# A change to a kernel

A Trainium2 kernel in Tile. Each change is traced through the code before it is run; then its result is given, and at the end why.

## The inputs

From the reference program:

~~~python
D_MODEL = 2048
BATCH = 1
SEQ = 256
DEPTH = 1
CHUNK = 64
N_HEADS_M = 4
HEAD_DIM_M = 256
D_M = N_HEADS_M * HEAD_DIM_M
N_HEADS_SB = 8
HEAD_DIM_SB = 128
D_SB = N_HEADS_SB * HEAD_DIM_SB
CONV_W = 4
D_FF = 5632
D_PLE = 256
Q_BLOCK = 128
ALPHA = (2.0 * DEPTH) ** 0.25
BETA = (8.0 * DEPTH) ** -0.25
LN_EPS = 1e-5
NEG_BIG = -1e30
F_BIAS_LO = 3.0
F_BIAS_HI = 6.0
IN_COLS = 4 * D_M + 2 * N_HEADS_M + 3 * D_SB + 2 * D_MODEL
kernel_name = "hybrid_mlstm_stickbreaking_macaron_deepnorm"
_drawn_inputs = setup_inputs
def setup_inputs(seed: int = 0) -> dict:
    key = jax.random.key(seed)
    ks = jax.random.split(key, 24)
    f32 = jnp.float32
    def nrm(k, shape, scale):
        return jax.random.normal(k, shape, f32) * scale
    col_scale = jnp.concatenate([
        jnp.ones((2 * D_M,), f32), jnp.full((D_M,), BETA, f32),
        jnp.ones((D_M + 2 * N_HEADS_M + 2 * D_SB,), f32), jnp.full((D_SB,), BETA, f32),
        jnp.ones((2 * D_MODEL,), f32)])
    f_bias = jnp.linspace(F_BIAS_LO, F_BIAS_HI, N_HEADS_M, dtype=f32)
    b_gates_m = jnp.concatenate([nrm(ks[5], (DEPTH, N_HEADS_M), 0.1),
                                 f_bias[None, :] + nrm(ks[6], (DEPTH, N_HEADS_M), 0.1)], axis=-1)
    return {
        "x": nrm(ks[0], (BATCH, SEQ, D_MODEL), 1.0),
        "p": nrm(ks[1], (DEPTH, BATCH, SEQ, D_PLE), 1.0),
        "ffn1_w1": nrm(ks[2], (DEPTH, D_MODEL, D_FF), D_MODEL ** -0.5),
        "ffn1_w3": nrm(ks[3], (DEPTH, D_MODEL, D_FF), D_MODEL ** -0.5),
        "ffn1_w2": nrm(ks[4], (DEPTH, D_FF, D_MODEL), BETA * D_FF ** -0.5),
        "ln1_g": 1.0 + nrm(ks[7], (DEPTH, D_MODEL), 0.02),
        "ln1_b": nrm(ks[8], (DEPTH, D_MODEL), 0.02),
        "w_in": nrm(ks[9], (DEPTH, D_MODEL, IN_COLS), D_MODEL ** -0.5) * col_scale,
        "b_gates_m": b_gates_m,
        "conv_m": nrm(ks[10], (DEPTH, CONV_W, 2 * D_M), CONV_W ** -0.5),
        "norm_m": 1.0 + nrm(ks[11], (DEPTH, D_M), 0.02),
        "w_up_m": nrm(ks[12], (DEPTH, D_M, D_MODEL), BETA * D_M ** -0.5),
        "w_up_sb": nrm(ks[13], (DEPTH, D_SB, D_MODEL), BETA * D_SB ** -0.5),
        "w_out": nrm(ks[14], (DEPTH, D_MODEL, D_MODEL), BETA * D_MODEL ** -0.5),
        "ln2_g": 1.0 + nrm(ks[15], (DEPTH, D_MODEL), 0.02),
        "ln2_b": nrm(ks[16], (DEPTH, D_MODEL), 0.02),
        "ffn2_w1": nrm(ks[17], (DEPTH, D_MODEL, D_FF), D_MODEL ** -0.5),
        "ffn2_w3": nrm(ks[18], (DEPTH, D_MODEL, D_FF), D_MODEL ** -0.5),
        "ffn2_w2": nrm(ks[19], (DEPTH, D_FF, D_MODEL), BETA * D_FF ** -0.5),
        "ln3_g": 1.0 + nrm(ks[20], (DEPTH, D_MODEL), 0.02),
        "ln3_b": nrm(ks[21], (DEPTH, D_MODEL), 0.02),
        "w_ple_gate": nrm(ks[22], (DEPTH, D_MODEL, D_MODEL), D_MODEL ** -0.5),
        "w_ple_proj": nrm(ks[23], (DEPTH, D_PLE, D_MODEL), D_PLE ** -0.5),
    }
def setup_inputs(seed=0):
    import zlib
    import numpy as np
    out = dict(_drawn_inputs(seed))
    spreads = {}
    factors = {'ln1_g': 3.088,
     'ln1_b': 2.885,
     'norm_m': 8.0,
     'ln2_g': 3.022,
     'ln2_b': 3.196,
     'ln3_g': 3.201,
     'ln3_b': 3.073}
    for name, (base, spread) in spreads.items():
        noise = np.random.default_rng([zlib.crc32(name.encode()), seed]).standard_normal(out[name].shape)
        drawn = base * np.exp(spread * noise) if base else spread * noise
        out[name] = jnp.asarray(drawn.astype(out[name].dtype))
    for name, factor in factors.items():
        out[name] = (out[name] * factor).astype(out[name].dtype)
    return out
~~~

## The kernel

This version passes the check below. Parts that the changes do not touch are left out, as marked.

~~~python
import heapq
from contextlib import ExitStack
import concourse.bass as bass
import concourse.tile as tile
from concourse import mybir
from concourse._compat import with_exitstack
F32 = mybir.dt.float32
F32R = mybir.dt.float32r
ACT = mybir.ActivationFunctionType
ALU = mybir.AluOpType
P = 128
S = 256
TT = S // P
D = 2048
FF = 5632
HM, DM = 4, 256
HS, DS = 8, 128
PLE = 256
ALPHA = 2.0 ** 0.25
EPS = 1e-5
COL = 512
PAGES = 51
TEMP_BUFS = 6
SEED_AHEAD = 5
HELD = {"ffn": (12, 6), "mix": (6, 6), "woven": (10, 6), "wide": (12, 6)}
RAW_EDGE, SPLIT_EDGE = 4, 11
EDGE = 6
SB_GROUPS = ((8, 9, 2, 3), (10, 11, 4, 5), (12, 13, 6, 7), (14, 15))
AHEAD = 3
PSUM_BUFS = 8
SKEW = 6
HEAD = 2
LAG = 12
TURNED = 30
WARM = 5
WARM2 = 6
TURN_GAP = 3.4
BANK_GAP = 3.0
STICK_GAP = 12.0
GATED_GAP = 16.0
DELAY = {
    "away": 5.0, "sig": 5.0, "form": 10.0, "form_step": 8.0, "ln_turn": 3.6, "ln_step": 2.1, "gb": 14.0, "h": 8.0, "silu": 6.0, "late": 9.0, "last": 5.0, "rest": 0.0, "mt": 3.2,
    "sbt": 4.6, "g0": 3.0, "g1": 4.0, "g2": 12.0, "cv0": 1.0, "cv1": 5.0, "cv2": 1.3,
    "m0": 4.0, "m1": 4.0, "m2": 2.0, "m3": 4.6, "m4": 4.6, "sa": 1.4, "s0": 6.5, "s1a": 4.0, "s1": 4.5, "s2": 3.0, "s3": 5.0, "s4": 5.5,
}
class Sched:
    def __init__(self):
        self.now = 0.0
        self.heap = []
        self.count = 0
        self.slots = []
    def spawn(self, gen, delay=0.0):
        self.count += 1
        heapq.heappush(self.heap, (self.now + delay, self.count, gen))
    def slot(self, delay, gap):
        due = self.now + delay
        for t in sorted(self.slots):
            if abs(t - due) < gap - 1e-9:
                due = t + gap
        self.slots = [t for t in self.slots if t > self.now - gap] + [due]
        return due - self.now
    def spaced(self, gen, delay, gap):
        self.spawn(gen, self.slot(delay, gap))
    def step(self):
        due, _, gen = heapq.heappop(self.heap)
        try:
            delay = next(gen)
        except StopIteration:
            return
        self.count += 1
        heapq.heappush(self.heap, (max(due, self.now) + delay, self.count, gen))
    def run(self):
        while self.heap and self.heap[0][0] <= self.now + 1e-9:
            self.step()
    def until(self, ready):
        while not ready():
            assert self.heap, "nothing left to run"
            self.step()
class ActT:
    def __init__(self, alloc, forms=None, later=False):
        self.alloc, self.soon = alloc, forms is not None and not later
        self.forms, self.whole = forms, {}
        self.tiles = {}
        self.left = {}
    def get(self, c, tt):
        if (c, tt) not in self.tiles:
            self.tiles[c, tt] = self.alloc()
            self.left[c, tt] = 4
        return self.tiles[c, tt]
    def mark(self, c, tt, n):
        self.left[c, tt] -= n
    def ready(self, c, tt):
        return self.left.get((c, tt)) == 0
def columns(name):
    if name != "w_in":
        return None
    sq, gates = 4 * DM * HM + 2 * HM, 4 * DM * HM
    out = [((c, COL),) for c in range(0, gates, COL)] + [((gates, 2 * HM + 2 * DS),)]
    for heads in SB_GROUPS:
        out.append(tuple((sq + h * DS, 2 * DS) for h in heads[::2]))
    return out + [((c, COL),) for c in range(sq + 2 * HS * DS, sq + 3 * HS * DS + 2 * D, COL)]
def laid_out(a, groups):
    import numpy as np
    rows, cols = a.shape
    parts = []
    for ranges in groups or [((c, COL),) for c in range(0, cols, COL)]:
        b = np.concatenate([a[:, c:c + n] for c, n in ranges], axis=1)
        parts.append(b.reshape(rows // (2 * P), 2, P, -1).transpose(0, 2, 1, 3).ravel())
    return np.concatenate(parts)
class Laid:
    def __init__(self, flat, rows, groups, cols=0):
        self.flat, self.at = flat, {}
        at = 0
        for ranges in groups or [((c, COL),) for c in range(0, cols, COL)]:
            n = sum(k for _, k in ranges)
            self.at[ranges] = at, n
            at += rows * n
    def page(self, r, col0, cols):
        at, n = self.at[tuple(col0) if isinstance(col0, list) else ((col0, cols),)]
        assert n == cols and r % (2 * P) == 0
        at += r * n
        return self.flat[at:at + 2 * P * n].rearrange("(p k c) -> p k c", k=2, c=n)
def whole(page):
    return page.rearrange("p k c -> p (k c)")
class Raw:
    def __init__(self, src, cols):
        self.src, self.cols, self.tile, self.early = src, cols, None, False
class Weight:
    def __init__(self, raw, loads, frees, make=None, after=None):
        self.raw, self.loads, self.frees, self.make, self.after = raw, loads, frees, make, after
        self.cols, self.uses, self.index, self.made, self.soon = raw.cols, 0, None, False, []
        self.by_load, self.needs = False, []
class Unit:
    def __init__(self, tile, tt, acc, act, chunk, sub, start, stop, done):
        self.tile, self.cols, self.tt, self.acc = tile, tile.cols, tt, acc
        self.act, self.chunk, self.sub = act, chunk, sub
        self.start, self.stop, self.done, self.onto, self.seed, self.closes = start, stop, done, False, None, True
        tile.uses += 1
class Boundary:
    pass
class Mode:
    def __init__(self, name):
        self.name = name
def weave(main, side):
    n = sum(u.cols for u in main if isinstance(u, Unit))
    out, at, seen = [], 0, 0
    for u in main:
        out.append(u)
        if isinstance(u, Unit):
            seen += u.cols
            while at < len(side) and at * n < seen * len(side):
                out.append(side[at])
                at += 1
    return out
def flat(pairs):
    return [u for p in pairs for u in p]
def skewed(pairs):
    return [p[0] for p in pairs] + [p[1] for p in pairs]
@with_exitstack
def kernel_body(
    ctx: ExitStack,
    tc: tile.TileContext,
    x, ffn1_w1, ffn1_w3, ffn1_w2, ln1_g, ln1_b, w_in, b_gates_m,
    w_up_m, w_up_sb, w_out, ln2_g, ln2_b, ffn2_w1, ffn2_w3, ffn2_w2, ln3_g, ln3_b,
    w_ple_gate, w_ple_proj, x_t, p_t, conv_t, gb1, gb2, gb3, out,
):
    nc = tc.nc
# ... lines 168 to 173 left out
    page_pool = ctx.enter_context(tc.tile_pool(name="page", bufs=PAGES))
    consts = ctx.enter_context(tc.tile_pool(name="consts", bufs=1))
    dram_pool = ctx.enter_context(tc.tile_pool(name="dram", bufs=1, space=bass.MemoryType.DRAM))
    temp_pool = ctx.enter_context(tc.tile_pool(name="temp", bufs=TEMP_BUFS))
    small = ctx.enter_context(tc.tile_pool(name="small", bufs=4))
    ps_pool = ctx.enter_context(tc.tile_pool(name="ps", bufs=PSUM_BUFS, space=bass.MemoryType.PSUM))
# ... lines 180 to 182 left out
    def temp():
        sched.until(lambda: temps[0] < TEMP_BUFS)
        temps[0] += 1
        return temp_pool.tile([P, COL], F32, name="temp", tag="temp")
    def drop(n=1):
        temps[0] -= n
    def bank(delay):
        return sched.slot(delay, BANK_GAP)
    def misc(shape):
        return ps_pool.tile(shape, F32, name="ms", tag="ps")
    def big(shape=(P, 1024)):
        return page_pool.tile(list(shape), F32, name="big", tag="page")
    def act_tile():
        return page_pool.tile([P, 2, 4, P], F32R, name="actT", tag="page")
# ... lines 197 to 199 left out
    def use_table(func):
        if func in tables and tables[func] != table[0]:
            table[0] = tables[func]
            nc.scalar.preload_act_table_set(table[0])
    def activate(out, in_, func, **kw):
        use_table(func)
        nc.scalar.activation(out, in_, func, **kw)
    ones = consts.tile([P, P], F32, name="ones")
    nc.vector.memset(ones[:], 1.0)
    ident = consts.tile([P, P], F32, name="ident")
    nc.gpsimd.affine_select(ident[:], ones[:], pattern=[[-1, P]], compare_op=ALU.is_equal,
                            fill=0.0, base=0, channel_multiplier=1)
    eps = consts.tile([P, 1], F32, name="eps")
    nc.vector.memset(eps[:], EPS)
    res = {}
    def xres(t, c0, n=COL):
        return res[t, c0 // 1024][:, c0 % 1024:c0 % 1024 + n]
    def load_x(c, ts):
        if c not in xT.whole:
            xT.whole[c] = big()
        n = slice(ts.start * COL, ts.stop * COL)
        at = c * P * 2 * COL + ts.start * P * COL
        nc.sync.dma_start(out=xT.whole[c][:, n], in_=x_t[at:at + len(ts) * P * COL].rearrange("(q n) -> q n", q=P))
    rows = {}
    def load_rows():
        for k in range(2):
            for t in range(TT):
                rows[t, k] = big()
                nc.sync.dma_start(out=rows[t, k][:], in_=x[t * P:(t + 1) * P, k * 1024:(k + 1) * 1024])
    away = dram_pool.tile([S, D], F32, name="away")
    def put_away(t, k):
        nc.sync.dma_start(out=away[t * P:(t + 1) * P, k * 1024:(k + 1) * 1024], in_=res.pop((t, k))[:])
        return
        yield
    def bring_back():
        for k in range(2):
            for t in range(TT):
                res[t, k] = big()
                nc.sync.dma_start(out=res[t, k][:], in_=away[t * P:(t + 1) * P, k * 1024:(k + 1) * 1024])
    tri = consts.tile([P, P], F32R, name="tri")
# ... lines 240 to 242 left out
    def make_tri():
        nc.scalar.copy(tri[:], lower)
        drop()
    bound = consts.tile([P, 1 + P], F32, name="bound")
# ... lines 247 to 249 left out
    def split_psum(hi, lo, ps):
        nc.scalar.copy(hi, ps)
        nc.vector.tensor_tensor(out=lo, in0=ps, in1=hi, op=ALU.subtract)
    def turn_four(ps, src):
        for k in range(4):
            nc.tensor.matmul(ps[:, k], src[:, k * P:(k + 1) * P], ident[:], is_transpose=True,
                             start=k == 0, stop=k == 3, skip_group_check=True)
    def transposed(src, act, c, t):
        ps = misc([P, 4, P])
        turn_four(ps, src)
        dst = act.get(c, t)
        whole = src[:, 0:COL].rearrange("q (k s) -> q k s", s=P)
        nc.scalar.copy(whole, ps[:])
        split_psum(dst[:, 0], dst[:, 1], whole)
        act.mark(c, t, 4)
# ... lines 265 to 279 left out
    def forms_later(act, c):
        act.whole[c] = big()
        for t in range(TT):
            hi, lo = (act.tiles[c, t][:, k].rearrange("q k s -> q (k s)") for k in range(2))
            nc.vector.tensor_tensor(out=act.whole[c][:, t * COL:(t + 1) * COL], in0=hi, in1=lo, op=ALU.add)
        yield 4.0
        yield from form_turn(act, c)
    def rows_of(w, r, col0, cols):
        return Raw(w.page(r, col0, cols), cols)
    def plain(raw):
        return Weight(raw, [raw], [raw])
    def group(w, rows, col0, cols, act, done, seed=None):
        accs = [{} for _ in range(TT)]
        pairs = []
        for i, r in enumerate(rows):
            tile = plain(rows_of(w, r, col0, cols))
            pairs.append([Unit(tile, t, accs[t], act, r // COL, r % COL // P,
                               i == 0, i == len(rows) - 1, done) for t in range(TT)])
            for u in pairs[-1]:
                u.onto = seed is not None
                u.seed = seed if i == 0 else None
        return pairs
    def seven(wa, ca, wb, cb, rows, cols, act, done, loaded, classical=()):
# ... lines 303 to 305 left out
        def unit(m, i, tile, src, half, sub):
            onto = m in (2, 4)
            u = Unit(tile, half, accs[m], src, i, sub, i == quads[0] and not onto,
                     i == quads[-1] and not (onto and classical), lambda ps, t, m=m: done(m, ps))
            u.onto, u.closes = onto, m not in ((1, 7, 3, 5) if classical else (1, 7))
            return u
        def plus(out, a, b):
            def make():
                nc.vector.tensor_tensor(out=out.tile[:, :, :cols], in0=a.tile[:, :, :cols], in1=b.tile[:, :, :cols],
                                        op=ALU.add)
            return make
        def plus_load(out, src):
            def make():
                nc.gpsimd.dma_start(out=whole(out.tile[:]), in_=whole(src), accum_op=ALU.add)
            return make
        one, rest, twos, fours, then = [], [], [], [], []
        for i in quads:
# ... lines 323 to 325 left out
            if i in loaded[0]:
                m5 = Weight(b11, [], [], plus_load(b11, b12.src), m1)
                m5.by_load = True
                m1.soon.append(m5)
            else:
                m5 = Weight(b11, [b12], [], plus(b11, b11, b12), m1)
            if i in loaded[1]:
                assert i in loaded[0]
                m7 = Weight(b12, [b12], [b12], plus_load(b12, b22.src), m1)
                m7.by_load = b12.early = True
                (m6 if i != quads[0] else m1).soon.append(m7)
            else:
                m7 = Weight(b12, [b12, b22] if i in loaded[0] else [b22], [b12], plus(b12, b12, b22),
                            m1 if i in loaded[0] else m5)
            m6 = Weight(b11, [b22] if i in loaded[1] else [], [], plus(b11, b11, b22), m5)
            m2 = Weight(b21, [b21], [])
            m4 = Weight(b11, [], [b11, b21], plus(b11, b11, b21), m6)
# ... lines 343 to 348 left out
        for i in range(len(quads) + 1):
            then += twos[i:i + 1] + (fours[i - 1:i] if i else [])
        for w, c, banks in ((wa, ca, (2, 4)), (wb, cb, (3, 5))):
            for i in classical:
# ... lines 353 to 363 left out
    def in_line(pairs):
        out = []
        for head, first, then in pairs:
            at = max(len(out) - 4, 0)
            out = out[:at] + head + out[at:] + first + then
        return out
    def both7(w, ca, cb, act, dest, ready, loaded):
        r, held = {}, {}
        def put(k, t, a, b, op):
            nc.vector.tensor_tensor(out=r[k, t], in0=a, in1=b, op=op)
        def rest():
            z = r[1, 1] = dest(1, 1)
            nc.vector.scalar_tensor_tensor(out=z, in0=held[7], scalar=-1.0, in1=r[1, 0],
                                           op0=ALU.mult, op1=ALU.subtract)
            nc.vector.tensor_tensor(out=held[7], in0=held[7], in1=r[0, 1], op=ALU.add)
            ready(1, 1)
            return
            yield
        def done(m, ps):
            held[m] = ps
            if m == 1:
                r[0, 1] = dest(0, 1)
                nc.scalar.copy(r[0, 1], ps)
            elif m == 2:
                r[0, 0] = dest(0, 0)
                nc.scalar.copy(r[0, 0], ps)
                ready(0, 0)
            elif m == 6:
                r[1, 0] = dest(1, 0)
                put(0, 1, ps, r[0, 1], ALU.add)
                put(1, 0, held[5], r[0, 1], ALU.add)
                sched.spawn(rest(), DELAY["rest"])
            elif m == 4:
                nc.scalar.copy(r[0, 1], ps)
                ready(0, 1)
            elif m == 3:
                sched.until(lambda: (1, 1) in r)
                put(1, 0, ps, r[1, 0], ALU.subtract)
                ready(1, 0)
        return seven(w, ca, w, cb, D, COL, act, done, loaded)
    program = []
    def mode(name):
        program.append(Mode(name))
    def boundary(name):
        program.append(Boundary())
        mode(name)
    class Norm:
        def __init__(self, g, b, gb, act, wait, away=None):
            self.gb_in = gb
            self.g_in, self.b_in, self.act, self.wait, self.away = g, b, act, wait, away
            self.whole, self.scaled = set(), set()
            self.stats, self.half = {}, {}
        def load(self):
            use_table(ACT.Sqrt)
            self.g = [big(), big()]
            self.gb = small.tile([P, 32], F32, name="gbT", tag="gbT", bufs=2)
            nc.sync.dma_start(out=self.gb[:], in_=self.gb_in)
            for k in range(2):
                ks = slice(k * 1024, (k + 1) * 1024)
                nc.sync.dma_start(out=self.g[k][:], in_=self.g_in[ks].partition_broadcast(P))
        def chunk(self, t, c):
            if t not in self.stats:
                self.stats[t] = small.tile([P, 4, 6], F32, name="stats", tag="stats", bufs=2)
            nc.vector.bn_stats(out=self.stats[t][:, c], in_=xres(t, c * COL))
            if c == 3:
                sched.spawn(self.finish(t))
        def finish(self, t):
            mv = small.tile([P, 2], F32, name="mv", tag="mv")
            nc.vector.bn_aggr(out=mv[:], in_=self.stats[t][:])
            rstd = small.tile([P, 1], F32, name="rstd", tag="rstd")
# ... lines 434 to 442 left out
        def turn(self, t, c):
# ... lines 444 to 446 left out
            if act.soon:
                if c not in act.whole:
                    act.whole[c] = big()
                whole = act.whole[c][:, t * COL:(t + 1) * COL]
            else:
                whole = temp()[:]
            whole = whole.rearrange("q (k s) -> q k s", s=P)
# ... lines 454 to 475 left out
                self.whole.update([(t, c), (t, c ^ 1)])
                if self.away:
                    sched.spawn(self.away(t, k), DELAY["away"])
            return
            yield
    def ffn(w1, w3, w2, act, norm, skew=True, ahead=(), before=None):
        fresh = before is None
        n = FF // COL
        hT = ActT(act_tile)
        def turn(src, c, t):
            transposed(src, hT, c, t)
            drop()
            return
            yield
        def up(c):
            s = {}
            def gate(ps, t):
                s[t] = temp()
                activate(s[t][:], ps, ACT.Silu)
            def hidden(ps, t):
                nc.vector.tensor_tensor(out=s[t][:], in0=ps, in1=s[t][:], op=ALU.mult)
                sched.spaced(turn(s[t], c, t), DELAY["h"] + 2.0 * t, TURN_GAP)
            return group(w1, range(0, D, 2 * P), c * COL, COL, act, gate), group(w3, range(0, D, 2 * P), c * COL, COL, act, hidden)
        def up7(c):
            r, held = {}, {}
            def both(out, a, b, op):
                nc.vector.tensor_tensor(out=out, in0=a, in1=b, op=op)
            def done(m, ps):
                held[m] = ps
                if m == 1:
                    r["u"] = temp()
                    nc.scalar.copy(r["u"][:], ps)
                elif m == 2:
                    r["g0"] = temp()
                    activate(r["g0"][:], ps, ACT.Silu)
                elif m == 6:
                    u, v, z = r["u"], temp(), temp()
                    both(u[:], ps, u[:], ALU.add)
                    both(v[:], held[5], u[:], ALU.add)
                    r["v"], r["z"] = v, z
                    sched.spawn(rest(), DELAY["rest"])
                elif m == 4:
                    activate(r["u"][:], ps, ACT.Silu)
                    sched.spawn(late(r["u"], r["v"], r["z"], r["g0"]), DELAY["late" if c < n - 1 else "last"])
                elif m == 3:
                    sched.until(lambda: "rest" in r)
                    both(r["v"][:], ps, r["v"][:], ALU.subtract)
            def rest():
                both(r["z"][:], held[7], r["v"][:], ALU.add)
                both(held[7], held[7], r["u"][:], ALU.add)
                r["rest"] = True
                return
                yield
            def late(u, v, z, g0):
                both(v[:], v[:], g0[:], ALU.mult)
                nc.vector.scalar_tensor_tensor(out=z[:], in0=z[:], scalar=-1.0, in1=u[:], op0=ALU.mult, op1=ALU.mult)
                drop(2)
                sched.spaced(turn(v, c, 0), DELAY["h"], TURN_GAP)
                sched.spaced(turn(z, c, 1), DELAY["h"] + 2.0, TURN_GAP)
                return
                yield
            return seven(w1, c * COL, w3, c * COL, D, COL, act, done, (range(c == 1, 4), range(1, 4)))
        def up74(c, classical):
            r, held = {}, {}
            def both(out, a, b, op):
                nc.vector.tensor_tensor(out=out, in0=a, in1=b, op=op)
            def done(m, ps):
                held[m] = ps
                if m == 1:
                    r["u"] = temp()
                    nc.scalar.copy(r["u"][:], ps)
                elif m == 6:
                    r["v"] = temp()
                    both(r["u"][:], ps, r["u"][:], ALU.add)
                    both(r["v"][:], held[5], r["u"][:], ALU.add)
                    nc.vector.scalar_tensor_tensor(out=held[5], in0=held[7], scalar=-1.0, in1=r["v"][:],
                                                   op0=ALU.mult, op1=ALU.subtract)
                    both(held[7], held[7], r["u"][:], ALU.add)
                    drop()
                elif m == 3:
                    both(ps, ps, r["v"][:], ALU.subtract)
                    drop()
                elif m in (-2, -4):
                    r[m] = temp()
                    activate(r[m][:], ps, ACT.Silu)
                elif m in (-3, -5):
                    x = r[m + 1]
                    both(x[:], ps, x[:], ALU.mult)
                    sched.spaced(turn(x, c, int(m == -5)), DELAY["h"] + 2.0 * (m == -5), TURN_GAP)
            return seven(w1, c * COL, w3, c * COL, D, COL, act, done, (range(1, 4), range(1, 4)), classical)
        def down(*chunks):
            pairs = []
            for g in range(D // COL):
                def put(ps, t, g=g):
                    if fresh and 0 in chunks:
                        if (t, g // 2) not in res:
                            res[t, g // 2] = big()
                        nc.scalar.copy(xres(t, g * COL), ps)
                    elif fresh and n - 2 in chunks:
                        nc.vector.scalar_tensor_tensor(out=xres(t, g * COL), in0=rows[t, g // 2][:, g % 2 * COL:(g % 2 + 1) * COL],
                                                       scalar=2.0 * ALPHA, in1=ps, op0=ALU.mult, op1=ALU.add)
                    elif n - 1 in chunks:
                        activate(xres(t, g * COL), ps, ACT.Copy, scale=0.5)
                        norm.chunk(t, g)
                    else:
                        nc.scalar.copy(xres(t, g * COL), ps)
                def seed(ps, t, g=g):
                    if 0 in chunks:
                        assert (t, g) in before.whole
                        activate(ps, xres(t, g * COL), ACT.Copy, scale=2.0 * ALPHA)
                    else:
                        nc.scalar.copy(ps, xres(t, g * COL))
                pairs += group(w2, [c * COL + r for c in chunks for r in (0, 2 * P)], g * COL, COL, hT, put,
                               None if fresh and 0 in chunks else seed)
            return pairs
        gate, hidden = up(0)
        program.extend((skewed(gate[:SKEW]) if skew else flat(gate[:SKEW])) + flat(gate[SKEW:]))
        side = in_line([up74(1, (2, 3))] + [up7(c) for c in range(2, n)])
        program.extend(flat(hidden)[:HEAD])
        program.extend(weave(flat(hidden)[HEAD:], side[:24]) + side[24:TURNED])
        main, side = flat(down(0)), side[TURNED:]
        for c in range(1, n - 2, 2):
            at = 56 + (LAG - TURNED) * (c == 1)
            program.extend(weave(main, side[:at]))
            main, side = flat(down(c, c + 1)), side[at:]
        program.extend(weave(main, side))
        if fresh:
            program.append(load_rows)
        program.append(norm.load)
        program.extend(ahead)
        tail = down(9) + down(10)
        program.extend(flat(tail[:-SKEW]) + skewed(tail[-SKEW:]))
        boundary("mix")
    xT = ActT(act_tile, ActT(act_tile))
    def start(c, t):
        dst = xT.get(c, t)
        split_psum(dst[:, 0], dst[:, 1],
                   xT.whole[c][:, t * COL:(t + 1) * COL].rearrange("q (k s) -> q k s", s=P))
        xT.mark(c, t, 4)
        if t == TT - 1:
            sched.spawn(form_turn(xT, c), DELAY["form"] + DELAY["form_step"] * c)
        return
        yield
    x1T = ActT(act_tile, ActT(act_tile), True)
    norm1 = Norm(ln1_g[0], ln1_b[0], gb1, x1T, (24.0, 3.0), put_away)
    ffn(*ffn1, xT, norm1, skew=False, ahead=[lambda: mixer_setup()])
    st = {}
    flags = set()
    def mixer_setup():
        st["sel"] = big()[0:HM, 0:HM * P].rearrange("q (h s) -> q h s", s=P)
        nc.vector.memset(st["sel"], 1.0)
        nc.gpsimd.affine_select(st["sel"], st["sel"], pattern=[[-1, HM], [0, P]], compare_op=ALU.is_equal,
                                fill=0.0, base=0, channel_multiplier=1)
        st["cw"] = small.tile([P, 72], F32, name="cw", bufs=1)
        nc.sync.dma_start(out=st["cw"][:], in_=conv_t)
        st["bi"] = small.tile([HM, 1], F32, name="bi", bufs=1)
        st["bf"] = small.tile([HM, 1], F32, name="bf", bufs=1)
        bg = b_gates_m[0].rearrange("(a h) -> a h", h=HM)
        nc.sync.dma_start(out=st["bi"][:], in_=bg[0].rearrange("(h o) -> h o", o=1))
        nc.sync.dma_start(out=st["bf"][:], in_=bg[1].rearrange("(h o) -> h o", o=1))
    def wait(*names):
        while not all(f in flags for f in names):
            yield 0.6
    sq0 = 2 * DM * HM + 2 * DM * HM + 2 * HM
    def sb_columns(ps, t, heads):
        n = len(heads) * DS
        stage = temp()
        nc.scalar.copy(stage[:, :n], ps[:, :n])
        sched.spaced(sb_turn(t, stage, heads), DELAY["sbt"], BANK_GAP)
    def sv_dest(k, t):
        if ("sv", t) not in st:
            st["sv", t] = big()
        return st["sv", t][:, k * COL:(k + 1) * COL]
    def sv_ready(k, t):
        flags.update(("sv", t, 4 * k + h) for h in range(4))
    def sb_turn(t, stage, heads):
        ps = misc([P, 4, P])
        for k in range(len(heads)):
            nc.tensor.transpose(ps[:, k], stage[:, k * P:(k + 1) * P], ident[:])
        for k in range(0, len(heads), 2):
            name, h = ("sq", "sk")[heads[k] // 8], heads[k] % 8
            if (name, "T", h // 4) not in st:
                st[name, "T", h // 4] = big().rearrange("q (h s) -> q h s", s=S)
            nc.scalar.copy(st[name, "T", h // 4][:, h % 4:h % 4 + 2, t * P:(t + 1) * P], ps[:, k:k + 2])
            flags.update([(name, t, h), (name, t, h + 1)])
        drop()
        return
        yield
    stage_g = {}
    def gates_done(ps, t):
        stage_g[t] = small.tile([P, 2 * HM], F32, name="gst", tag="gst", bufs=2)
        nc.scalar.copy(stage_g[t][:], ps[:, 0:2 * HM])
        sb_columns(ps[:, 2 * HM:], t, (0, 1))
        if t == TT - 1:
            sched.spawn(gates(), DELAY["g0"])
    def gates():
        ps = misc([HM, 2, S])
        for k in range(2):
            for t in range(TT):
                nc.tensor.transpose(ps[:, k, t * P:(t + 1) * P], stage_g[t][:, k * HM:(k + 1) * HM], ident[:])
        rows = big()
        ig, zf, sp, zero = (rows[0:HM, k * S:(k + 1) * S] for k in range(4))
        nc.vector.memset(zero, 0.0)
        nc.vector.tensor_scalar(out=ig, in0=ps[:, 0], scalar1=st["bi"][:, 0:1], scalar2=None, op0=ALU.add)
        nc.vector.tensor_scalar(out=zf, in0=ps[:, 1], scalar1=st["bf"][:, 0:1], scalar2=None, op0=ALU.add)
        yield DELAY["g0"]
        activate(sp, zf, ACT.Abs)
        activate(sp, sp, ACT.Exp, scale=-1.0)
        activate(sp, sp, ACT.Ln, bias=ones[0:HM, 0:1])
        yield DELAY["g1"]
        nc.vector.scalar_tensor_tensor(out=zf, in0=zf, scalar=0.0, in1=sp, op0=ALU.min, op1=ALU.subtract)
        nc.vector.tensor_tensor_scan(out=sp, data0=ones[0:HM, 0:1].broadcast_to([HM, S]), data1=zf,
                                     initial=0.0, op0=ALU.mult, op1=ALU.add)
        nc.vector.tensor_tensor(out=ig, in0=ig, in1=sp, op=ALU.subtract)
        nc.vector.tensor_tensor_scan(out=zf, data0=zero, data1=ig,
                                     initial=-3.0e38, op0=ALU.add, op1=ALU.max)
        nc.vector.tensor_tensor(out=sp, in0=sp, in1=zf, op=ALU.add)
        st["M"] = zf
        yield DELAY["g2"]
        ps = misc([P, 2, TT, HM])
        for k, src in enumerate((ig, sp)):
            for t in range(TT):
                nc.tensor.transpose(ps[:, k, t], src[:, t * P:(t + 1) * P], ident[0:HM, 0:HM])
        st["a"] = small.tile([P, TT, HM], F32, name="aT", bufs=1)
        st["em"] = small.tile([P, TT, HM], F32, name="em", bufs=1)
        nc.vector.tensor_copy(out=st["a"][:], in_=ps[:, 0])
        yield DELAY["g0"]
        activate(st["em"][:], ps[:, 1], ACT.Exp, scale=-1.0)
        flags.add("gates")
    def qk_done(which, g):
        stage = {}
        def done(ps, t):
            stage[t] = temp()
            nc.scalar.copy(stage[t][:], ps)
            if t == TT - 1:
                sched.spawn(conv(which, g, stage), DELAY["cv0"])
        return done
    def conv(which, g, stage):
        for e in range(2):
            h = 2 * g + e
# ... lines 716 to 720 left out
            if ("qk", h) not in st:
                st["qk", h] = page_pool.tile([P, 2, 2, S], F32, name="qk", tag="page")
            acc = temp().rearrange("q (k s) -> q k s", s=S)
            def w(j, k):
                b = j * 16 + 8 * which + 2 * h + k
                return st["cw"][:, b:b + 1]
# ... lines 727 to 739 left out
    def v_done(g):
        def done(ps, t):
            st["v", t, g] = big()[:, 0:2 * (DM + 1)].rearrange("q (h d) -> q h d", d=DM + 1)
            nc.scalar.copy(st["v", t, g][:, :, DM:], ones[:, 0:2].rearrange("q (h d) -> q h d", d=1))
            nc.scalar.copy(st["v", t, g][:, :, 0:DM], ps.rearrange("q (h d) -> q h d", d=DM))
            flags.add(("v", t, g))
        return done
    def mo_dest(k, t):
        if ("mo", t) not in st:
            st["mo", t] = big()
        return st["mo", t][:, k * COL:(k + 1) * COL]
    def sigmoids(parts):
        for a, flag in parts:
            activate(a, a, ACT.Sigmoid)
            flags.add(flag)
        return
        yield
    def in_two(tile, flag):
        have = []
        def ready(k, t):
            have.append((tile(t)[:, k * COL:(k + 1) * COL], flag(k, t)))
            if len(have) % 2 == 0:
                sched.spawn(sigmoids(have[-2:]), DELAY["sig"])
        return ready
    mo_ready = in_two(lambda t: st["mo", t], lambda k, t: ("mo", t, k))
    ymT, ysbT = ActT(act_tile), ActT(act_tile)
    def diag(tl):
        return tl[:, 0:512].rearrange("q (a s) -> q a s", s=S)[:, :, 0:P]
    def causal(tl, strict):
        b = bound[:, 1 - strict:1 - strict + P].rearrange("q (a s) -> q a s", a=1).broadcast_to([P, 2, P])
        nc.vector.tensor_tensor(out=diag(tl), in0=diag(tl), in1=b, op=ALU.min)
    ym_away = dram_pool.tile([2 * TT * P, 2 * 4 * P], F32, name="ymaway")
    def ym_rows(c, t):
        r = (c * TT + t) * P
        return ym_away[r:r + P, :].rearrange("p (k a q) -> p k a q", k=2, a=4)
    def put_ym_away(c, t):
        nc.sync.dma_start(out=ym_rows(c, t), in_=ymT.tiles.pop((c, t))[:].bitcast(F32))
        return
        yield
    def bring_ym_back(units):
        def one(c, t):
            ymT.tiles[c, t] = act_tile()
            nc.sync.dma_start(out=ymT.tiles[c, t][:].bitcast(F32), in_=ym_rows(c, t))
        out = []
        for i in range(0, len(units), 4):
            out += [lambda i=i: one(i // 8, i // 4 % 2)] + units[i:i + 4] if i < 16 else units[i:i + 4]
        return out
    def mlstm(h):
# ... lines 788 to 806 left out
        mv = small.tile([P, TT, 2], F32, name="hmv", tag="hmv")
        r = small.tile([P, TT], F32, name="hr", tag="hr")
        den = small.tile([P, TT], F32, name="den", tag="den", bufs=2)
# ... lines 810 to 812 left out
        for t in range(TT):
# ... lines 814 to 818 left out
            nc.scalar.copy(den[:, t:t + 1], ps[:, DM:])
            yield DELAY["m2"] if t else bank(DELAY["m2"])
        nc.vector.tensor_scalar(out=r[:], in0=den[:], scalar1=-1.0, scalar2=None, op0=ALU.mult)
        nc.vector.tensor_tensor(out=r[:], in0=den[:], in1=r[:], op=ALU.max)
# ... lines 823 to 829 left out
        for t in range(TT):
            stats = small.tile([P, 6], F32, name="hst", tag="hst")
            nc.vector.bn_stats(out=stats[:], in_=hs[:, t])
            nc.vector.bn_aggr(out=mv[:, t], in_=stats[:])
        rstd = small.tile([P, TT, 1], F32, name="hrs", tag="hrs")
# ... lines 835 to 878 left out
        n = slice(0, 3 * P)
        activate(z[:, n], ps[:], ACT.Copy, scale=DS ** -0.5)
        activate(sp[:, n], ps[:], ACT.Abs, scale=DS ** -0.5)
        yield DELAY["sa"]
        activate(sp[:, n], sp[:, n], ACT.Exp, scale=-1.0)
        activate(sp[:, n], sp[:, n], ACT.Ln, bias=ones[:, 0:1])
        yield DELAY["s0"]
        nc.vector.scalar_tensor_tensor(out=sp[:, n], in0=z[:, n], scalar=0.0, in1=sp[:, n], op0=ALU.max, op1=ALU.add)
        causal(sp, 1)
        yield DELAY["s1a"]
        halves = act_tile()
        hi, lo = (halves[:, k].rearrange("q a s -> q (a s)") for k in range(2))
        nc.scalar.copy(hi[:, n], sp[:, n])
        nc.vector.tensor_tensor(out=lo[:, n], in0=sp[:, n], in1=hi[:, n], op=ALU.subtract)
        yield bank(DELAY["s1"])
        ps = misc([P, 3 * P])
        nc.tensor.matmul(ps[:], tri[:], hi[:, n], start=True, stop=False)
        nc.tensor.matmul(ps[:], tri[:], lo[:, n], start=False, stop=False)
        nc.tensor.matmul(ps[:, P:2 * P], ones[:], sp[:, 2 * P:3 * P], start=False, stop=True)
        nc.vector.tensor_tensor(out=z[:, n], in0=z[:, n], in1=ps[:], op=ALU.subtract)
        drop()
        yield DELAY["s2"]
        activate(z[:, n], z[:, n], ACT.Exp)
        yield DELAY["s3"]
        causal(z, 1)
        yield bank(DELAY["s4"])
        ps = misc([P, S])
        for s in range(2):
            nc.tensor.matmul(ps[:, P * s:], st["sv", s][:, h * DS:(h + 1) * DS], z[:, 256 * s:256 + P * s],
                             start=(s == 0), stop=(s == 1))
        parts = [(ysbT.get(h // 4, t)[:, :, h % 4], ps[:, t * P:(t + 1) * P]) for t in range(TT)]
        for dst, src in parts:
            nc.scalar.copy(dst[:, 0], src)
        for dst, src in parts:
            nc.vector.tensor_tensor(out=dst[:, 1], in0=src, in1=dst[:, 0], op=ALU.subtract)
        for t in range(TT):
            ysbT.mark(h // 4, t, 1)
        drop()
    def in_sequence(gens):
        for g in gens:
            yield from g
    head = group(w_in, range(0, D, 2 * P), 0, COL, x1T, qk_done(0, 0))
    program.extend(skewed(head[:SKEW]) + flat(head[SKEW:]))
    program.extend(flat(group(w_in, range(0, D, 2 * P), 4096, 2 * HM + 2 * DS, x1T, gates_done)))
    for which, g in ((0, 1), (1, 0), (1, 1)):
        program.extend(flat(group(w_in, range(0, D, 2 * P), which * 1024 + g * COL, COL, x1T, qk_done(which, g))))
        if which == 0:
            program.append(lambda: [sched.spawn(forms_later(x1T, c), 4.0 + 12.0 * c) for c in range(4)])
    program.append(lambda: [sched.spawn(in_sequence([mlstm(a), mlstm(a + 1)])) for a in (0, 2)])
    def v(g):
        return flat(group(w_in, range(0, D, 2 * P), 2048 + g * COL, COL, x1T, v_done(g)))
    def sb(*heads):
        col0 = [(sq0 + h * DS, 2 * DS) for h in heads[::2]]
        return flat(group(w_in, range(0, D, 2 * P), col0, len(heads) * DS, x1T,
                          lambda ps, t: sb_columns(ps, t, heads)))
    heads = iter(range(HS))
    def lane():
        for h in heads:
            yield from stick(h)
    mergedT = ActT(act_tile)
    ga0 = sq0 + 3 * HS * DS
    gt = {}
    def gate_done(g, half):
        def done(ps, t):
            if (g, t) not in gt:
                gt[g, t] = big()
            activate(gt[g, t][:, half * COL:(half + 1) * COL], ps, ACT.Sigmoid)
            flags.add(("gate", g, t, half))
        return done
    def merged(g, t):
        return gt[g // 2 * 2, t][:, g % 2 * COL:(g % 2 + 1) * COL]
    def up_done(g, half, last):
        def done(ps, t):
            sched.until(lambda: ("gate", g, t, half) in flags)
            a = gt[g, t][:, half * COL:(half + 1) * COL]
            nc.vector.tensor_tensor(out=a, in0=ps, in1=a, op=ALU.mult)
            if last:
                nc.vector.tensor_tensor(out=merged(g, t), in0=gt[g, t][:, 0:COL], in1=gt[g, t][:, COL:], op=ALU.add)
                if g == 3:
                    sched.spawn(merge_turn(g, t), DELAY["mt"])
        return done
    def merge_turn(g, t):
        transposed(merged(g, t), mergedT, g, t)
        return
        yield
    def branch(g, half):
        return flat(group(w_in, range(0, D, 2 * P), ga0 + half * D + g * COL, COL, x1T, gate_done(g, half)))
    def ups(g, swap=False):
        parts = [flat(group(w_up_m, range(0, HM * DM, 2 * P), g * COL, COL, ymT, up_done(g, 0, swap))),
                 flat(group(w_up_sb, range(0, HS * DS, 2 * P), g * COL, COL, ysbT, up_done(g, 1, not swap)))]
        if swap:
            parts.reverse()
        return parts[0] + parts[1]
    every = (range(4), range(4))
    def gate_dest(g):
        def dest(k, t):
            if (g, t) not in gt:
                gt[g, t] = big()
            return gt[g, t][:, k * COL:(k + 1) * COL]
        return dest
    later = (range(1, 4), range(1, 4))
    def pair(g):
        return both7(w_in, ga0 + g * COL, ga0 + D + g * COL, x1T, gate_dest(g), in_two(lambda t: gt[g, t], lambda k, t: ("gate", g, t, k)), every)
    program.append(lambda: [sched.spawn(lane()) for _ in range(2)])
    program.append(lambda: sched.spawn(in_sequence([gated(h) for h in range(HM)])))
    gate = branch(0, 1)
    main = v(0) + v(1) + sb(*SB_GROUPS[0]) + sb(*SB_GROUPS[1]) + [Mode("wide")] + sb(*SB_GROUPS[2]) + sb(*SB_GROUPS[3]) + [lambda: sched.spawn(lane())] + branch(0, 0) + gate[:4] + bring_ym_back(gate[4:] + ups(0)) + ups(1) + ups(2)
    mode("woven")
    program.extend(weave(main, in_line([both7(w_in, sq0 + 2 * HS * DS, sq0 + 2 * HS * DS + COL, x1T, sv_dest, sv_ready, later),
                                   both7(w_in, 3072, 3072 + COL, x1T, mo_dest, mo_ready, every), pair(1), pair(2), pair(3)])))
    mode("mix")
    program.append(bring_back)
    program.append(lambda: [sched.spawn(merge_turn(g, t), 1.0 + 2.0 * g + t) for g in range(3) for t in range(TT)])
    program.extend(ups(3))
    x2T = ActT(act_tile, ActT(act_tile))
    norm2 = Norm(ln2_g[0], ln2_b[0], gb2, x2T, (46.0, 4.0))
    def out_done(g):
        def done(ps, t):
            assert (t, g) in norm1.whole
            xs = xres(t, g * COL)
            nc.vector.scalar_tensor_tensor(out=xs, in0=xs, scalar=ALPHA, in1=ps, op0=ALU.mult, op1=ALU.add)
            norm2.chunk(t, g)
        return done
    for g in range(4):
        pairs = group(w_out, range(0, D, 2 * P), g * COL, COL, mergedT, out_done(g))
        if g == 3:
            program.extend(flat(pairs[:-SKEW]) + skewed(pairs[-SKEW:]))
        else:
            program.extend(flat(pairs))
        if g == 1:
            program.append(norm2.load)
    boundary("ffn")
    x3T = ActT(act_tile)
    norm3 = Norm(ln3_g[0], ln3_b[0], gb3, x3T, (10.0, 3.0))
    ffn(*ffn2, x2T, norm3, before=norm2)
    pT = ActT(act_tile)
    proj = {}
    def load_p():
        raw = temp()
        nc.sync.dma_start(out=raw[:], in_=p_t)
        for t in range(TT):
            sched.spawn(turn_p(raw.rearrange("q (t k s) -> q t k s", t=TT, s=P), t), 8.0)
    def turn_p(raw, t):
        dst = pT.get(0, t)
        split_psum(dst[:, 0, 0:2], dst[:, 1, 0:2], raw[:, t])
        pT.mark(0, t, 4)
        if t == TT - 1:
            drop()
        return
        yield
    def proj_done(g):
        def done(ps, t):
            if (g // 2, t) not in proj:
                proj[g // 2, t] = big()
            nc.scalar.copy(proj[g // 2, t][:, (g % 2) * COL:(g % 2 + 1) * COL], ps)
        return done
    def ple_done(g, n):
        def done(ps, t):
            sched.until(lambda: (t, g) in norm3.whole)
            ys = [temp()[:, :n] for _ in range(COL // n)]
            for k, y in enumerate(ys):
                activate(y, ps[:, k * n:(k + 1) * n], ACT.Sigmoid)
            for k, y in enumerate(ys):
                c0 = g * COL + k * n
                nc.vector.tensor_tensor(out=y, in0=y, in1=proj[c0 // 1024, t][:, c0 % 1024:c0 % 1024 + n], op=ALU.mult)
                nc.vector.tensor_tensor(out=y, in0=y, in1=xres(t, c0, n), op=ALU.add)
                nc.sync.dma_start(out=out[t * P:(t + 1) * P, c0:c0 + n], in_=y)
                drop()
        return done
    at = len(program) - 24
    program.insert(at, load_p)
    for g in range(4):
        program.extend(flat(group(w_ple_proj, range(0, PLE, 2 * P), g * COL, COL, pT, proj_done(g))))
    for g, n in enumerate((COL, COL, COL, COL // 2)):
        pairs = group(w_ple_gate, range(0, D, 2 * P), g * COL, COL, x3T, ple_done(g, n))
        program.extend(flat(pairs) if n == COL else flat(pairs[:-2]) + skewed(pairs[-2:]))
    def warm(n):
        ps = misc([P, P])
        for _ in range(n):
            nc.tensor.matmul(ps[:], ones[:], ones[:], start=True, stop=True)
    warm(WARM)
    weights, edges, modes = [], [], [(0, "ffn")]
    for u in program:
        if isinstance(u, Boundary):
            edges.append(len(weights))
        elif isinstance(u, Mode):
            modes.append((len(weights), u.name))
        elif isinstance(u, Unit) and u.tile.index is None:
            u.tile.index = len(weights)
            weights.append(u.tile)
    raws = []
    for r in (r for w in weights for r in w.loads):
        raws.insert(len(raws) - (AHEAD if r.early else 0), r)
    splits = {}
    pos = {"load": 0, "split": 0, "at": 0, "raw": 0}
    def at_edge(j):
        return any(-EDGE <= j - e < EDGE for e in edges)
    def limits(j):
        if at_edge(j):
            return RAW_EDGE, SPLIT_EDGE
        return HELD[[m for e, m in modes if e <= j][-1]]
    def pieces(j):
        return [slice(0, 1), slice(1, 2)] if j < 2 else [slice(0, 2)]
    def loads(most=len(raws)):
        while pos["load"] < most and pos["raw"] < (4 if pos["at"] < 6 else limits(pos["split"])[0]):
            j = pos["load"]
            r = raws[j]
            r.tile = page_pool.tile([P, 2, COL], F32, name="raw", tag="page")
            dst, src = r.tile[:, :, :r.cols], r.src
            if r.cols == COL:
                dst, src = whole(dst), whole(src)
            nc.sync.dma_start(out=dst, in_=src)
            pos["load"] += 1
            pos["raw"] += 1
    def make(j):
        if j >= len(weights):
            return
        w = weights[j]
        if w.after is not None and w.after.index >= pos["split"]:
            return
        if w.make and not w.made and not w.by_load and all(r.tile is not None for r in w.loads + w.needs):
            w.make()
            w.made = True
    def split_one():
        j = pos["split"]
        w = weights[j]
        make(j)
        assert w.made or not w.make
        r = w.raw.tile[:, :, :w.cols]
        splits[j] = [page_pool.tile([P, 2, COL], F32R, name="split", tag="page") for _ in range(2)]
        hi, lo = (h[:, :, :w.cols] for h in splits[j])
# ... lines 1110 to 1126 left out
    def splits_due():
        most = pos["at"] + 3 if pos["at"] < 8 else len(weights)
        while pos["split"] < most and len(splits) < limits(pos["split"])[1]:
            split_one()
            if at_edge(pos["split"]):
                break
    for c in range(4):
        if c == 0:
            loads(1)
            for t in range(TT):
                load_x(0, range(t, t + 1))
        else:
            load_x(c, range(TT))
        for t in range(TT):
# ... lines 1141 to 1149 left out
    live = set()
    def open_bank(u):
        u.acc["ps"] = ps_pool.tile([P, COL], F32, name="mm", tag="ps")
        live.add(id(u.acc))
        if u.seed:
            u.seed(u.acc["ps"][:, :u.cols], u.tt)
    def seeds_due(n):
        for u in units[n:n + SEED_AHEAD]:
            if u.seed and "ps" not in u.acc and len(live) < PSUM_BUFS - 1:
                open_bank(u)
# ... lines 1160 to 1194 left out
_INS = ["x", "ffn1_w1", "ffn1_w3", "ffn1_w2", "ln1_g", "ln1_b", "w_in", "b_gates_m",
        "w_up_m", "w_up_sb", "w_out", "ln2_g", "ln2_b", "ffn2_w1", "ffn2_w3", "ffn2_w2", "ln3_g", "ln3_b",
        "w_ple_gate", "w_ple_proj"]
_OUTS = [((1, S, D), "float32")]
def columns_first(x, p, conv_m, norm_m, **rest):
    import numpy as np
    blocks = np.asarray(x).reshape(TT, P, 4, 4, P).transpose(2, 0, 4, 3, 1)
    out = {"x_t": np.concatenate([blocks[0].ravel(), blocks[1:].transpose(0, 2, 1, 3, 4).ravel()]),
           "p_t": np.asarray(p).reshape(TT, P, 2, P).transpose(3, 0, 2, 1).reshape(P, COL),
           "conv_t": np.concatenate([np.asarray(conv_m).reshape(-1, P), np.asarray(norm_m).reshape(-1, P)]).T}
    for n in (1, 2, 3):
        out[f"gb{n}"] = np.concatenate([np.asarray(rest[f"ln{n}_{v}"]).reshape(-1, P) for v in "gb"]).T
    return out
def kernel(**inputs):
# ... lines 1209 to 1213 left out
    for name in _INS:
# ... lines 1215 to 1218 left out
        args.append(nc.dram_tensor(f"in_{name}_dram", a.shape, mybir.dt.from_np(a.dtype), kind="ExternalInput").ap())
    for name, a in columns_first(**inputs).items():
        arrays[f"in_{name}_dram"] = a = np.ascontiguousarray(a)
        args.append(nc.dram_tensor(f"in_{name}_dram", a.shape, mybir.dt.from_np(a.dtype), kind="ExternalInput").ap())
    for i, (shape, dtype) in enumerate(_OUTS):
        dt = mybir.dt.from_np(np.dtype(dtype))
        args.append(nc.dram_tensor(f"out_{i}_dram", shape, dt, kind="ExternalOutput").ap())
# ... lines 1226 to 1230 left out
~~~

## The check

Each version is built for the chip and then run in the instruction-level simulator with its race detector on. The run must end, and the outputs must be finite and agree with the reference within bounds. A version can fail by a data race, a semaphore race, a deadlock, NaN or inf, wrong values, a read of memory that it has not written, or a refusal by the build. The simulator fills memory that was never written with NaN and refuses most reads of bytes that still belong to an earlier tile. Tile gives a tile its slot at its first write; tiles of one tag take their slots in the order in which the code first writes them, while other ready work may be reordered; a deadlock over slots is found when the kernel is built.

## Change 1, to the kernel above

~~~diff
--- before.py
+++ after.py
@@ -22,16 +22,15 @@
 PAGES = 51
 TEMP_BUFS = 6
 SEED_AHEAD = 5
-HELD = {"ffn": (12, 6), "mix": (6, 6), "woven": (10, 6), "wide": (12, 6)}
+HELD = {"early": (13, 8), "ffn": (12, 6), "mix": (6, 6), "woven": (10, 6), "wide": (12, 6)}
 RAW_EDGE, SPLIT_EDGE = 4, 11
 EDGE = 6
 SB_GROUPS = ((8, 9, 2, 3), (10, 11, 4, 5), (12, 13, 6, 7), (14, 15))
 AHEAD = 3
 PSUM_BUFS = 8
 SKEW = 6
-HEAD = 2
 LAG = 12
-TURNED = 30
+TURNED = 12
 WARM = 5
 WARM2 = 6
 TURN_GAP = 3.4
@@ -588,15 +587,17 @@
                 pairs += group(w2, [c * COL + r for c in chunks for r in (0, 2 * P)], g * COL, COL, hT, put,
                                None if fresh and 0 in chunks else seed)
             return pairs
+        mode("early")
         gate, hidden = up(0)
-        program.extend((skewed(gate[:SKEW]) if skew else flat(gate[:SKEW])) + flat(gate[SKEW:]))
+        program.extend((skewed(gate[:SKEW]) if skew else flat(gate[:SKEW])) + flat(gate[SKEW:] + hidden))
         side = in_line([up74(1, (2, 3))] + [up7(c) for c in range(2, n)])
-        program.extend(flat(hidden)[:HEAD])
-        program.extend(weave(flat(hidden)[HEAD:], side[:24]) + side[24:TURNED])
+        program.extend(side[:TURNED])
         main, side = flat(down(0)), side[TURNED:]
         for c in range(1, n - 2, 2):
             at = 56 + (LAG - TURNED) * (c == 1)
             program.extend(weave(main, side[:at]))
+            if c == 1:
+                mode("ffn")
             main, side = flat(down(c, c + 1)), side[at:]
         program.extend(weave(main, side))
         if fresh:
@@ -991,7 +992,7 @@
     program.append(lambda: [sched.spawn(merge_turn(g, t), 1.0 + 2.0 * g + t) for g in range(3) for t in range(TT)])
     program.extend(ups(3))
     x2T = ActT(act_tile, ActT(act_tile))
-    norm2 = Norm(ln2_g[0], ln2_b[0], gb2, x2T, (46.0, 4.0))
+    norm2 = Norm(ln2_g[0], ln2_b[0], gb2, x2T, (12.0, 3.0))
     def out_done(g):
         def done(ps, t):
             assert (t, g) in norm1.whole
~~~

### Trace

1. The diff, in order.
 - `HELD` gains `"early": (13, 8)`: up to 13 raw pages and 8 splits, tag `page`. `HEAD` is removed.
 - `TURNED` goes from 30 to 12, which moves the start of `down(0)`.
 - `mode("early")` is added at the start of each `ffn` program, so it acts in both feed-forward blocks.
 - `hidden` is now emitted in full after `gate`, no longer woven with `side[:24]`. Then `side[:12]` is emitted alone.
 - `mode("ffn")` is added after the weave of `down(0)`.
 - `norm2` wait goes from (46.0, 4.0) to (12.0, 3.0): the timing of `xres` rewrites and of the release of the `g` pages.

2. Is `HEAD` still read? Its only printed uses were `flat(hidden)[:HEAD]` and `[HEAD:]`, and both are gone. No name fault appears in the printed lines.

3. Is any unit lost or emitted twice? `gate` has 8 rows x 2 = 16 units and `hidden` has 16. `side` holds 30 units for `up74` (two quads x 7 = 14, two classical chunks x 8 = 16), then 9 x 28 = 252, in all 282.
 - New order: `side[:12]`, then `at = 56 + (12 - 12) = 56`, so 68 units are consumed after c == 1.
 - Old order: 30 + (56 - 18) = 30 + 38 = 68.
 - c = 3, 5, 7 then reach 124, 180 and 236, and the last weave takes 46. Every unit appears once.

4. Do the new modes select properly? `modes` begins `(0, "ffn")` and gains `(0, "early")`. `limits` takes the last entry with `e <= j`, so "early" wins at once. In the second block `boundary("ffn")` and `mode("early")` have one index; the later entry wins, after the `at_edge` window. The key exists, so there is no KeyError.

5. Is `down(0)` fed in time? Its units need `hT` chunk 0. `hidden` ends before `side[:12]`, and its turns are due 8 and 10 time units later, spaced by 3.4. Twelve units of about six 512-column matmuls at 0.216 µs give about 15 µs. Chunk 0 is therefore ready around then; readiness handling lies in the left-out main loop. Chunk 1 is first needed by `down(1, 2)`, after side unit 68, while its units end at 31.

6. Does the second block's seed see scaled rows? `seed` asserts `(t, g) in before.whole`. `down(0)` now starts after 32 + 12 = 44 units (about 57 µs) instead of 62 (about 80 µs). The wait drops from 46 to 12, which is 34 earlier against 23 lost. The margin therefore grows, provided the wait is the leading delay; `finish` and `turn` are partly left out. Nothing printed trips the assert.

7. PSUM: the product order within `side` is unchanged, and `down(0)` banks were already woven with side units. `seeds_due` is bounded by `len(live) < PSUM_BUFS - 1`. `hidden` without woven sevens holds fewer banks than before. Tile supplies the semaphores and the bank dependencies.

8. Temps: `temp()` runs `sched.until(lambda: temps[0] < TEMP_BUFS)`, and removing the `hidden`/`side` overlap lowers demand. No trouble there.

9. Pages. The tag has 51 slots. A tile still to be accessed later in emission order cannot release its slot before that access, so more than 51 such tiles at one point has no way out if all those accesses wait behind the blocked write. The weight side at full caps is as follows.
 - "ffn": 12 raws + 6 x 2 split pages = 24.
 - "early": 13 + 8 x 2 = 29.
 `loads` fills to its cap whenever called, and `splits_due` allocates two pages while the source raw is still being read, so both caps can be held together.

10. The activation side in either block: `act` has 4 chunks x 2 tiles = 8. `forms` serves the four sum operands of a seven-product scheme. Each operand covers half a chunk and two fit a tile, so about 2 tiles x 4 chunks = 8 (`form_turn` and `seven` are left out in part, so this is inferred). `res` is 4. That makes 20 when all of them stand.

11. Does this count fit the unchanged steady state? During `down(1, 2)` the `hT` chunks 1 and 2 give 4 tiles and chunk 3 gives 2: 20 + 24 + 6 = 50. Chunk 4's last products end near 0.82 of an 88-unit weave, 16 units before the end. Its turns come 17 or more µs later, when chunk 1 has made its last read. So 50 of 51 holds and the count agrees with a passing kernel.

12. The same count under "early". In the weave of `down(0)`, 16 main units run with 56 side units, 3.5 side units per main unit.
 - First trip: 16 (`xT` and forms) + 29 + 2 (`hT` chunk 0) = 47.
 - After main unit 4: `put` creates `res` k=0 for two t: 49.
 - Side unit 31 falls at main unit (31 - 12)/3.5, about 5; its turns come about 10 µs later, near main unit 7 or 8: `hT` chunk 1 adds 2, giving 51.
 - Main unit 12: `res` k=1 adds 2, giving 53. Chunk 0 is still read by main units 13 to 16.

13. Has the limit already dropped to "ffn" by then? `limits(pos["split"])` looks about 8 weights ahead. At main unit 12, two main weights and about 14 side weights remain before the mode mark, some 16. The split position is still in "early", so 29 applies.

14. The second block: all four `res` pages stand from the start, so 16 + 4 + 29 + 2 = 51 before chunk 1, and 53 once its two tiles come. The shorter norm wait frees the two `g` pages early but does not alter this sum. Old numbers at the same place: 20 + 24 + 4 = 48.

15. Weighing. Unit order, names, modes, banks and seeds close. Page demand rises by 5 where slack was 3, giving 53 against 51: a slot wait whose release lies behind it in emission order, found at the build. The form tile count and the main loop are unseen, and an error of two pages there would turn it into a pass. The forecast is a slot deadlock, with real doubt.

Verdict before the run: it deadlocks (chance of passing: 46 in 100).

### Result

The version deadlocked.

~~~text
DeadlockException: Deadlock detected!
Tile split_13152 (needed by I-13154, InstTensorCopy from kernel.py::1112) is waiting for a slot of tag 'page' of pool 'page' (bufs=51); all of that tag's slots are held by actT_11885, actT_11910, actT_11959, actT_11978, actT_11996, actT_12020, actT_12045, actT_12070, actT_12162, actT_12165, actT_12250, actT_12253, actT_12344, actT_12347, actT_12439, actT_12457, actT_12460, actT_12482, actT_12848, actT_12894, big_11027, big_11029, big_11031, big_11033, raw_12903, raw_12957, raw_12971, raw_12993, raw_13026, raw_13028, raw_13058, raw_13089, raw_13091, raw_13117, raw_13119, raw_13131, raw_13133, s [cut]
If the tiles on a line above must be live at the same time, raise bufs= for their tag or give some of them another tag.
  line 1227, in kernel: with tile.TileContext(nc) as tc:
~~~

## Trying a fix

Steps 14 and 15 hold. The message prints 20 `actT`, 4 `big` and 13 `raw` pages; its tail is cut, likely 14 splits. `split_13152` is then the 52nd page, its partner the 53rd. Giving up at least two from `"early": (13, 8)` brings the sum to at most 51.

~~~diff
--- before.py
+++ after.py
@@ -23,5 +23,5 @@
 TEMP_BUFS = 6
 SEED_AHEAD = 5
-HELD = {"early": (13, 8), "ffn": (12, 6), "mix": (6, 6), "woven": (10, 6), "wide": (12, 6)}
+HELD = {"early": (12, 7), "ffn": (12, 6), "mix": (6, 6), "woven": (10, 6), "wide": (12, 6)}
 RAW_EDGE, SPLIT_EDGE = 4, 11
 EDGE = 6
~~~

The early cap becomes 12 + 7 x 2 = 26 pages. With 24 activation and `res` pages that gives 50 of 51, still one split deeper than "ffn". The new order, `TURNED` and the norm wait stay. The risk is `hT` chunk 2: if both its tiles come before chunk 0 is finished and the early cap still stands, the sum is 52. The mode mark should have lowered the cap by then, so a pass is likelier. Chance of passing: 77 in 100.

The patched version passed the check.

The run confirms that early caps of 12 raws and 7 splits end the slot deadlock; it was not run on a chip. The patch cures the fault for the check by lowering demand. It gives up one raw and one split of prefetch, leaving the raw cap equal to "ffn". The message does not show that at least two pages must go; the run tested three pages fewer. Whether the early cap falls before `hT` chunk 2 comes rests on the left-out main loop.

## Why change 1 failed

Tiles of one tag are first written in code order, as the stated check says. When `split_13152` needed its slot, the accesses that would release the held pages still came later in the code, and the build found no other ready work that freed one. `len(splits) < limits(pos["split"])[1]` bounds only the splits and never looks at the activation pages on the same tag. Before the change, "ffn" held 24 weight pages, 48 in all at this place, and that slack protected it.

On a chip. The build stops while the instructions are being ordered, so no program exists and nothing reaches a chip.

The trace in hindsight. The forecast was right, and for the real cause. Steps 9 and 14 decided it. Step 12 is likely false in its outcome for the first block: the holders fit the second block, so the first evidently did not deadlock. Step 10 rested on left-out `form_turn` and `seven`; the holder list fits its 8 form tiles. Step 5's times were estimates, and step 13's split position leaned on the unseen main loop. The patched version passed with a count of 50, which fits the sum but does not show that every peak in it coincides. The doubt about two pages of error is settled for the failing build only.

To carry over. When a change raises prefetch caps on a tag shared with activations, add raws, two pages per split, and every activation, form and residual tile live in each block that uses the mode, and compare with `bufs`. A sum of caps slightly over the limit is a strong warning rather than proof, since the peaks may not coincide.
